# A change to a kernel

A Trainium2 kernel in raw Bass. Each change is traced through the code before it is run; then its result is given, and at the end why.

## The inputs

From the reference program:

~~~python
D_MODEL = 1024
BATCH = 1
SEQ = 256
DEPTH = 2
DEC_BATCH = 8
DEC_SEQ = 1
PAST_LEN = 2048
PAGE_SIZE = 128
N_A_LAYERS = DEPTH // 2
N_B_LAYERS = DEPTH - N_A_LAYERS
ML_HEADS = 4
ML_DK = 128
ML_DV = 256
ML_CHUNK = 128
ML_IN_W = 2 * ML_HEADS * ML_DK + 2 * ML_HEADS * ML_DV + 2 * ML_HEADS
ML_FORGET_BIAS = 3.0
M_INIT = -1e30
MLA_HEADS = 8
NOPE_DIM = 128
ROPE_DIM = 64
V_DIM = 128
Q_LORA = 384
KV_LORA = 256
ROPE_THETA = 10000.0
Q_BLOCK = 128
N_EXPERTS = 64
TOP_K = 8
N_GROUPS = 8
TOPK_GROUPS = 4
EXPERT_FF = 256
SHARED_FF = 256
ROUTED_SCALE = 2.5
EXPERT_BLOCK = 128
NORM_EPS = 1e-6
kernel_name = 'yoco_mlstm_mla_moe_adaln_step'
~~~

The reference program's inputs, by name, type and shape:

~~~text
x_prompt: float32 [1, 256, 1024]
x_sample: float32 [8, 1, 1024]
state_mlstm_C: float32 [1, 8, 4, 128, 256]
state_mlstm_n: float32 [1, 8, 4, 128]
state_mlstm_m: float32 [1, 8, 4]
cache_latent: float32 [160, 128, 256]
cache_krope: float32 [160, 128, 64]
page_table: int32 [8, 16]
c_prompt: float32 [1, 1024]
c_sample: float32 [8, 1024]
w_ada: float32 [2, 1024, 6144]
b_ada: float32 [2, 6144]
g_mix: float32 [2, 1024]
g_ffn: float32 [2, 1024]
w_mlstm_in: float32 [1, 1024, 3080]
b_mlstm_gates: float32 [1, 8]
g_mlstm_head: float32 [1, 1024]
w_mlstm_out: float32 [1, 1024, 1024]
w_ada_kv: float32 [1024, 2048]
b_ada_kv: float32 [2048]
g_kv_in: float32 [1024]
w_dkv: float32 [1024, 320]
g_kv_lat: float32 [256]
w_uk: float32 [256, 8, 128]
w_uv: float32 [256, 8, 128]
w_dq: float32 [1, 1024, 384]
g_q_lat: float32 [1, 384]
w_uq: float32 [1, 384, 1536]
w_mla_out: float32 [1, 1024, 1024]
w_router: float32 [2, 1024, 64]
b_router: float32 [2, 64]
w_exp_gate: float32 [2, 64, 1024, 256]
w_exp_up: float32 [2, 64, 1024, 256]
w_exp_down: float32 [2, 64, 256, 1024]
w_sh_gate: float32 [2, 1024, 256]
w_sh_up: float32 [2, 1024, 256]
w_sh_down: float32 [2, 256, 1024]
g_final: float32 [1024]
~~~

## The kernel

This version passes the check below. Parts that the changes do not touch are left out, as marked.

~~~python
from contextlib import ExitStack
import numpy as np
import concourse.bass as bass
from concourse import mybir
ALU = mybir.AluOpType
ACT = mybir.ActivationFunctionType
F32 = mybir.dt.float32
I32 = mybir.dt.int32
AX_X = mybir.AxisListType.X
P = 128
D = 1024
KC = D // P
TP = 256
TS = 8
T = TP + TS
TPAD = 3 * P
H = 4
DK, DV = 128, 256
L = 128
VA = DV + 1
AH = 8
NOPE, ROPE, VD = 128, 64, 128
QL, CL = 384, 256
PAGES, PAGE = 16, 128
E = 64
FF = 256
EPS = 1e-6
M_INIT = -1e30
NEG = -1e30
ROUTED_SCALE = 2.5
ATT_SCALE = float(NOPE + ROPE) ** -0.5
NMOD = 2 * 48 + 16
RING = 6
TILE = 2048
SLOTS = 64
MAXOVER = 32
NPAIR = (E + MAXOVER) // 2 + 2
C_ID, C_STRIU, C_TRIU, C_CAUS, C_ONES = 0, 128, 256, 384, 512
C_SEL = 640
C_IOTA = C_SEL + 4 * 128
C_COS = C_IOTA + 64
C_SIN = C_COS + T
C_ROT = C_SIN + T
C_VALID = C_ROT + 64
C_EPS = C_VALID + 3
C_SELF = C_EPS + 1
C_PMOD = C_SELF + 8
C_TOK = C_PMOD + 1
C_ROWS = C_TOK + 3
NCONST = C_ROWS + 36
# ... lines 51 to 81 left out
    def __init__(self, eng, sem, base=0):
        self.eng, self.sem, self.base, self.n = eng, sem, base, 0
    def step(self, ins):
        self.n += 1
        ins.then_inc(self.sem, 1)
        self.eng.wait_ge(self.sem, self.base + self.n)
    def mark(self, ins):
        self.n += 1
        ins.then_inc(self.sem, 1)
def rep(ap, axis, n):
    a = ap.unsqueeze(axis)
    shape = list(a.shape)
    shape[axis] = n
    return a.to_broadcast(shape)
def decoder_step(nc, a, outs):
    (y_p, y_s, o_pC, o_pn, o_pm, o_plat, o_pkr, o_sC, o_sn, o_sm, o_slat, o_skr) = outs
    ctx = ExitStack()
    with ctx:
        def sb(name, shape, dt=F32):
            return ctx.enter_context(nc.sbuf_tensor(name, shape, dt))
        NORM = {tag: n + 1 for n, tag in enumerate(("mix0", "head", "ffn0", "mix1", "lat", "ql", "ffn1", "fin"))}
        H_READY = {tag: n + 1 for n, tag in enumerate(("mix0", "ffn0", "kv", "mix1", "ffn1"))}
        VEC = {tag: n + 1 for n, tag in enumerate((
            "cs_rows", "zeros", "gate_abs", "rows_u", "rows_m", "mix_h",
            "cache_idx", "kr_raw", "lat_T", "kr_T", "ql_T", "q_rope", "y_T"))}
        PES = {tag: n + 1 for n, tag in enumerate((
            "gates", "nT_ps", "u_ps", "kr_rot", "lat_tok_ps"))}
        sems = {}
        def ev(name):
            if name not in sems:
                sems[name] = ctx.enter_context(nc.semaphore("s_" + name))
            return sems[name]
        h_rows = nc.dram_tensor("h_rows", [T, D], F32, kind="Internal").ap()
        slot_token = nc.dram_tensor("slot_token", [P * NPAIR, 1], I32, kind="Internal").ap()
        y_slots = nc.dram_tensor("y_slots", [SLOTS * (E + MAXOVER), D], F32, kind="Internal").ap()
        ps = ctx.enter_context(nc.psum_tensor("ps", [P, 8, 512], F32))
# ... lines 118 to 120 left out
        hT = sb("hT", [P, KC, TPAD])
# ... lines 122 to 130 left out
        small = sb("small", [P, 512])
# ... lines 132 to 138 left out
        ones = cst[:, C_ONES:C_ONES + P]
        eps_col = cst[:, C_EPS:C_EPS + 1]
        one_col = cst[:, C_ONES:C_ONES + 1]
        B_MIX, B_FFN, B_KV, B_FIN, B_HEAD, B_LAT, B_QL = 0, 16, 32, 40, 48, 56, 58
        def carve():
            at = [0]
            def take(*shape, parts=P, dt=F32):
                n = int(np.prod(shape))
                v = arena[0:parts, at[0]:at[0] + n]
                at[0] += n
                assert at[0] <= 26800, at[0]
                if dt is not F32:
                    v = v.bitcast(dt)
                if len(shape) > 1:
                    names = "abcd"[:len(shape)]
                    v = v.rearrange(f"p ({' '.join(names)}) -> p {' '.join(names)}",
                                    **{k: s for k, s in zip(names, shape)})
                return v
# ... lines 157 to 190 left out
        def tile_k(w, c0, n):
            return w.rearrange("(k p) n -> p k n", p=P)[:, :, c0:c0 + n]
        def slot(s, k, n):
            return ring[:, s, 0:k * n].rearrange("p (k n) -> p k n", k=k)
        w_in, w_out = a["w_mlstm_in"][0], a["w_mlstm_out"][0]
        ADA = [(a["w_ada"][r // 3], r % 3) if r < 6 else (a["w_ada_kv"], 0) for r in range(7)]
# ... lines 197 to 199 left out
        def shared_tiles(l):
            return [(tile_k(a["w_sh_gate"][l], 0, FF), KC, FF), (tile_k(a["w_sh_up"][l], 0, FF), KC, FF),
                    (a["w_sh_down"][l].rearrange("(k p) n -> p k n", p=P), 2, D)]
# ... lines 203 to 206 left out
        IN_AT = [KC + 3 * i for i in range(12)]
        OUT_AT = len(straight_a)
        straight_a += out_tiles + shared_tiles(0)
        N_A = len(straight_a)
        def ada_at(r, k):
            n = KC * r + k
            return n if n < KC else n + 1 + (n - KC) // 2 if n < KC + 24 else n + 12
        take = carve()
        shT = take(KC, T)
        hs = take(2, T)
        sgs = take(2, T)
# ... lines 218 to 226 left out
        cmp = take(E, parts=E)
# ... lines 228 to 274 left out
        def straight_b():
            uq = a["w_uq"][0].rearrange("(k p) n -> p k n", p=P)
            t = [(tile_k(a["w_dkv"], 0, 256), KC, 256), (tile_k(a["w_dkv"], 256, 64), KC, 64),
                 (tile_k(a["w_dq"][0], 0, 256), KC, 256), (tile_k(a["w_dq"][0], 256, 128), KC, 128)]
            t += [(uq[:, :, c:min(c + 576, 1536)], 3, min(576, 1536 - c)) for c in range(0, 1536, 576)]
            t += [(a["w_uk"].rearrange("(k p) h n -> p k (h n)", p=P), 2, AH * NOPE),
                  (a["w_uv"].rearrange("(k p) h n -> p k (h n)", p=P), 2, AH * VD)]
            t += [(tile_k(a["w_mla_out"][0], i * 256, 256), KC, 256) for i in range(4)]
            return t + shared_tiles(1)
        tiles_b = straight_b()
        N_B = len(tiles_b)
        sh_at = [N_A - 3, N_B - 3]
        B_SLOT = 2
        first_slot = [N_A % RING, (B_SLOT + N_B) % RING]
        assert first_slot[0] % 3 == 0 and first_slot[1] % 3 == 0
        def pair_slots(l, j, u):
            s = (first_slot[l] + 3 * u) % RING
            return (ring if j == 0 else ring_b)[:, s:s + 3, :]
# ... lines 293 to 304 left out
                def one(w, e):
                    return w[e] if isinstance(e, int) else w[bass.ds(e, 1)].rearrange("e p m -> p (e m)")
                def pair_tiles(j, es, wait):
                    for u in range(2):
                        v = pair_slots(l, j, u)
                        for x, w in enumerate((gate, up)):
                            wait("gu", j, u, x)
                            sp.dma_start(v[:, x, :], one(w, es[u])
                                         ).then_inc(ev(f"gu_in{l}_{j}"), 16)
                    for u in range(2):
                        wait("dn", j, u, 2)
                        sp.dma_start(pair_slots(l, j, u)[:, 2, :], one(down, es[u])
                                     ).then_inc(ev(f"dn_in{l}_{j}"), 16)
                def steady(i):
                    def wait(what, j, u, x):
                        if u == 0 and x in (0, 2):
                            sp.wait_ge(ev(f"{what}{l}"), i * 2 + j)
                    return wait
# ... lines 323 to 335 left out
            def first_a(what, j, u, x):
                if j == 0:
                    sp.wait_ge(ev("usedA"), N_A - RING + 3 * u + x + 1)
                elif what == "gu" and u == 0 and x == 0:
                    sp.wait_ge(ev("x_out"), KC)
                    sp.wait_ge(ev("stored"), 64)
# ... lines 342 to 349 left out
            def first_b(what, j, u, x):
                if j == 0:
                    sp.wait_ge(ev("usedB"), N_B - RING + 3 * u + x + 1)
                elif what == "gu" and u == 0 and x == 0:
                    sp.wait_ge(ev("x1_out"), KC)
                    sp.wait_ge(ev("stored1"), 64)
            experts(1, first_b)
        @block.scalar
        def _(act):
            A = nc.scalar
            chain = Chain(act, ev("act_steps"))
            def load(dst, src, what):
                act.dma_start(dst, src).then_inc(ev(what), 16)
# ... lines 363 to 381 left out
            def turn_out(r):
                act.wait_ge(ev("usedA"), ada_at(r, KC - 1) + 1)
                if r >= 2:
                    act.wait_ge(ev("mod_turned"), r - 1)
                A.activation(mod_rows[:, r % 2, :], ps[:, 7, :], ACT.Copy).then_inc(ev("mod_row"), 1)
            def norm_root(tag, bank, width, n, reps=1, cols=T):
                act.wait_ge(ev("norm_sum"), NORM[tag])
                for r in range(reps):
                    chain.mark(A.activation(rs[:, r, 0:cols], ps[:, bank + r, 0:cols], ACT.Ln, bias=eps_col,
                                            scale=1.0 / width))
                act.wait_ge(chain.sem, chain.n)
                A.activation(rs[:, 0:reps, 0:cols], rs[:, 0:reps, 0:cols], ACT.Exp, scale=-0.5
                             ).then_inc(ev("norm_rs"), 1)
# ... lines 395 to 432 left out
            def moe_act(l):
# ... lines 434 to 436 left out
                for t in range(3):
                    n = P if t < 2 else TS
                    act.wait_ge(ev("h_row_ps"), 3 * l + t + 1)
                    chain.step(A.activation(h_row[0:n, t, :].rearrange("r (k p) -> r k p", k=KC),
                                            ps[0:n, 1 + 2 * t:3 + 2 * t, :].rearrange("r a (p k) -> r k (a p)", k=KC),
                                            ACT.Copy))
                    act.dma_start(h_rows[t * P:t * P + n, :], h_row[0:n, t, :]).then_inc(ev("h_stored"), 16)
                for j in range(2):
                    if j == 0:
                        act.wait_ge(ev("used" + "AB"[l]), sh_at[l] + 1)
                    A.activation(sgs[:, j, :], ps[:, 3 + j, 0:T], ACT.Silu).then_inc(ev("sh_silu"), 1)
                act.wait_ge(ev("table"), 2 * l + 2)
                n = act.value_load(niter[0:1, l:l + 1], min_val=E // 4 + 1, max_val=(E + MAXOVER) // 4)
# ... lines 450 to 453 left out
                with act.Fori(0, n) as i:
                    for j in range(2):
                        act.wait_ge(ev(f"gu{l}"), i * 2 + (j + 2))
                        A.activation(sg[:, j, :], ps[:, 2 + j, 0:FF], ACT.Silu).then_inc(ev(f"silu{l}"), 1)
                        act.wait_ge(ev(f"hbT_ps{l}"), i * 2 + (j + 1))
                        A.activation(hbT[:, j, :], ps[:, 6, 0:2 * P], ACT.Copy).then_inc(ev(f"hbT{l}"), 1)
# ... lines 460 to 502 left out
            def cache_out(b, g):
                act.wait_ge(ev("c_turned"), b * 12 + (g + 1))
                dst = latcT[:, g // 4, (g % 4) * 512:(g % 4 + 1) * 512] if g < 8 else krcT[:, (g - 8) * 512:(g - 7) * 512]
                src = ps[:, g % 4, :] if g < 8 else ps[0:ROPE, g % 4, :]
                A.activation(dst, src, ACT.Copy).then_inc(ev("c_out_a"), 1)
            def seq_act(b, more):
                for g in (1, 3, 5, 7) if more else ():
                    cache_out(b + 1, g)
                act.wait_ge(ev("seq_vector"), b * 5 + 3)
                A.activation(pss, pss, ACT.Exp).then_inc(ev("s_exp"), 1)
                for g in (9, 11) if more else ():
                    cache_out(b + 1, g)
# ... lines 515 to 521 left out
            for h in range(AH):
                if h < AH - 1:
                    act.wait_ge(ev("o_ps"), h + 1)
                else:
                    act.wait_ge(ev("usedB"), 9)
                A.activation(hT[:, h, 0:T], ps[:, h % 2, 0:T], ACT.Copy).then_inc(ev("o_T"), 1)
            norm_root("ffn1", 2, D, 1)
            moe_act(1)
# ... lines 530 to 540 left out
        def _(pe):
            def mm(out, lhsT, rhs, start=True, stop=True):
                return nc.tensor.matmul(out, lhsT, rhs, start=start, stop=stop)
            def tr(out, in_, parts=P):
                return nc.tensor.matmul(out, in_, ident[0:parts, 0:parts], start=True, stop=True,
                                        is_transpose=True)
# ... lines 547 to 561 left out
            def norm_sum(tag, bank, src, groups=1):
                pe.wait_ge(ev("norm_sq"), NORM[tag])
                n = KC // groups
                for g in range(groups):
                    for c in range(n):
                        ins = mm(ps[:, bank + g, 0:T], ones, src[:, g * n + c, 0:T], c == 0, c == n - 1)
                ins.then_inc(ev("norm_sum"), 1)
            at = [0]
            def next_tile(k, n):
                q = at[0]
                at[0] += 1
                if q < N_A:
                    pe.wait_ge(ev(f"loadedA{q % RING}"), 16 * (q // RING + 1))
                    return slot(q % RING, k, n)
                q -= N_A
                s = (B_SLOT + q) % RING
                pe.wait_ge(ev(f"loadedB{s}"), 16 * (q // RING + 1))
                return slot(s, k, n)
            def turn_mod(r):
                pe.wait_ge(ev("mod_row"), r + 1)
                for q in range(4):
                    ins = mm(ps[:, 7, 36 * q:36 * q + 36], mod_rows[:, r % 2, q * P:(q + 1) * P],
                             cst[:, C_ROWS:C_ROWS + 36])
                ins.then_inc(ev("mod_turned"), 1)
            ada_next = [0]
            def ada(tiles):
                for _ in range(tiles):
                    r, k = divmod(ada_next[0], KC)
                    ada_next[0] += 1
                    assert at[0] == ada_at(r, k)
                    w = next_tile(1, 2048)
                    if r and k == 0:
                        pe.wait_ge(ev("mod_in"), r)
                    for g in range(4):
                        ins = mm(ps[32 * g:32 * g + 32, 7, :], csT[:, k, :], w[:, 0, g * 512:(g + 1) * 512],
                                 k == 0, k == KC - 1)
                    ins.then_inc(ev("usedA"), 1)
# ... lines 599 to 603 left out
            turn_mod(0)
            def projections(ph, tiles, rhs, free, between=0):
                m = 0
                for q in range(tiles):
                    w = next_tile(KC, 256)
                    for j in range(2):
                        if m >= 2:
# ... lines 611 to 613 left out
                        for k in range(KC):
                            ins = mm(ps[:, m % 2, 0:T], w[:, k, j * P:(j + 1) * P], rhs[:, k, 0:T],
                                     k == 0, k == KC - 1)
                        ins.then_inc(ev(("used" if j else "half") + ph), 1)
                        m += 1
                    ada(between)
            pe.wait_ge(ev("h_ready"), H_READY["mix0"])
            pe.wait_ge(ev("in_ml"), 64)
            for g in range(2):
                for k in range(KC):
                    ins = mm(ps[0:H, 4 + g, 0:T], wg[:, k, 4 * g:4 * g + 4], hT[:, k, 0:T], k == 0, k == KC - 1)
            ins.then_inc(ev("pe_done"), 1)
            tr(ps[:, 2, 300:332], nrow[0:H * TS, :], H * TS).then_inc(ev("pe_done"), 1)
            projections("A", 12, hT, "proj_out", between=2)
            pe.wait_ge(ev("proj_out"), 24)
            pe.wait_ge(ev("vec_done"), VEC["rows_u"])
# ... lines 630 to 640 left out
            for h in range(H):
# ... lines 642 to 666 left out
                for t in range(2):
# ... lines 668 to 672 left out
                    o = ps[:, 6, t * L:(t + 1) * L]
                    ins = mm(o, ones, smat[:, t, :], True, t == 0)
                    if t:
                        ins = mm(o, nb, qw, False, True)
                ins.then_inc(ev("head_tensor"), 1)
            pe.wait_ge(ev("seq_prod"), 1)
            mm(ps[:, 6, 256:256 + 2 * H * TS], ones, smp[:, 0:2, :]).then_inc(ev("seq_ps"), 1)
            pe.wait_ge(ev("seq_prod"), 2)
            pe.wait_ge(ev("head_vector"), 6 * H)
# ... lines 682 to 697 left out
                ins.then_inc(ev("s_qc"), 1)
                pe.wait_ge(ev("s_kone"), b + 1)
                for h in range(H):
                    if n >= 2:
                        pe.wait_ge(ev("s_cnew"), n - 1)
                    mm(ps[:, 3 + n % 2, 0:DV], k_one[:, h * P:(h + 1) * P], v_row[:, h * DV:(h + 1) * DV]
                       ).then_inc(ev("s_outer"), 1)
                    n += 1
            turn_mod(6)
            pe.wait_ge(ev("seq_prod"), 3)
            tr(ps[0:H * TS, 5, 0:P], smp[:, 4, :]).then_inc(ev("seq_ps"), 1)
            pe.wait_ge(ev("head_vector"), 6 * H - 1)
            tr(ps[0:H, 0, 0:P], small[:, 16:20]).then_inc(ev("seq_ps"), 1)
            norm_sum("head", 0, xn, H)
            pe.wait_ge(ev("vec_done"), VEC["mix_h"])
            projections("A", 4, hh, "x_out")
            norm_sum("ffn0", 2, xn)
            def moe_pe(l, ph):
                pe.wait_ge(ev("h_ready"), H_READY[f"ffn{l}"])
                pe.wait_ge(ev("in_router"), 64)
                for t in range(3):
                    for k in range(KC):
                        ins = mm(ps[:, 0, t * E:(t + 1) * E], hT[:, k, t * P:(t + 1) * P], wrt[:, l, k, :],
                                 k == 0, k == KC - 1)
                ins.then_inc(ev("logits"), 1)
                for t in range(3):
                    n = P if t < 2 else TS
                    for c in range(KC):
                        ins = tr(ps[0:n, 1 + 2 * t + c // 4, (c % 4) * P:(c % 4 + 1) * P], hT[:, c, t * P:t * P + n])
                    ins.then_inc(ev("h_row_ps"), 1)
                pe.wait_ge(ev("h_stored"), 48 * l + 48)
                for g in range(2):
                    w = next_tile(KC, FF)
                    for j in range(2):
                        for k in range(KC):
                            ins = mm(ps[:, 3 + 2 * g + j, 0:T], w[:, k, j * P:(j + 1) * P], hT[:, k, 0:T],
                                     k == 0, k == KC - 1)
                    ins.then_inc(ev("used" + ph), 1)
                pe.wait_ge(ev("mask"), 3 * l + 3)
                mask = rt[:, 7]
                striu = cst[:, C_STRIU:C_STRIU + P]
                for t in range(3):
                    for s in range(t + 1):
                        mm(ps[:, 0, (3 + t) * E:(4 + t) * E], striu if s == t else ones, mask[:, s, :], s == 0, s == t)
                for t in range(3):
                    ins = mm(ps[0:E, 7, 0:1], mask[:, t, :], ones[:, 0:1], t == 0, t == 2)
                ins.then_inc(ev("route_ps"), 1)
                pe.wait_ge(ev("route_in"), 2 * l + 1)
                mm(ps[:, 7, 72:72 + E], over[:, 0:P], striu[0:E, 0:E])
                mm(ps[0:E, 7, 136:137], cst[0:E, C_TRIU:C_TRIU + E], over[:, 0:1])
                mm(ps[0:1, 7, 137:138], over[:, 0:1], ones[0:E, 0:1]).then_inc(ev("route_ps"), 1)
                pe.wait_ge(ev("route_in"), 2 * l + 2)
                mm(ps[0:1, 3, 0:E], ones[0:E, 0:1], cmp).then_inc(ev("route_ps"), 1)
                pe.wait_ge(ev("sh_hidden"), l + 1)
                w = next_tile(2, D)
                for m in range(KC):
                    if m >= 2:
                        pe.wait_ge(ev("sh_out"), 8 * l + m - 1)
                    for k in range(2):
                        ins = mm(ps[:, 1 + m % 2, 0:T], w[:, k, m * P:(m + 1) * P], hs[:, k, :], k == 0, k == 1)
                    ins.then_inc(ev("sh_down" if m < KC - 1 else "used" + ph), 1)
                n = pe.value_load(niter[0:1, l:l + 1], min_val=E // 4 + 1, max_val=(E + MAXOVER) // 4)
                pe.wait_ge(ev("sh_out"), 8 * l + KC)
                pe.sem_inc(ev(f"xgT_ps{l}"), 1)
                pe.sem_inc(ev(f"gu{l}"), 1)
                pe.sem_inc(ev(f"dn{l}"), 1)
                def turn(j):
                    for c in range(KC):
                        ins = tr(ps[:, c // 4, (c % 4) * P:(c % 4 + 1) * P], xg[:, j, c * P:(c + 1) * P])
                    ins.then_inc(ev(f"xgT_ps{l}"), 1)
                pe.wait_ge(ev(f"gath{l}_0"), 16)
                pe.wait_ge(ev(f"xgT{l}"), 1)
                turn(0)
                with pe.Fori(0, n) as i:
                    for j in range(2):
                        pe.wait_ge(ev(f"xgT{l}"), i * 2 + (j + 2))
                        pe.wait_ge(ev(f"hb{l}"), i * 2 + (j + 1))
                        pe.wait_ge(ev(f"gu_in{l}_{j}"), i * 64 + 64)
                        nc.tensor.nop(nofuse=True)
                        for k in range(KC):
                            for u in range(2):
                                w = pair_slots(l, j, u)[:, 0:2, k * FF:(k + 1) * FF]
                                ins = mm(ps[u * SLOTS:(u + 1) * SLOTS, 2 + j, :].rearrange("p (x n) -> p x n", x=2),
                                         xgT[:, j, k, u * SLOTS:(u + 1) * SLOTS], w, k == 0, k == KC - 1)
# ... lines 782 to 813 left out
            pe.wait_ge(ev("h_ready"), H_READY["kv"])
            w = next_tile(KC, 256)
            for j in range(2):
                for k in range(KC):
                    ins = mm(ps[:, j, 0:T], w[:, k, j * P:(j + 1) * P], hkv[:, k, :], k == 0, k == KC - 1)
            ins.then_inc(ev("usedB"), 1)
            w = next_tile(KC, ROPE)
            for k in range(KC):
                ins = mm(ps[0:ROPE, 4, 0:T], w[:, k, :], hkv[:, k, :], k == 0, k == KC - 1)
            ins.then_inc(ev("usedB"), 1)
            def sum_chunks(tag, bank, src, n):
                pe.wait_ge(ev("norm_sq"), NORM[tag])
                for c in range(n):
                    ins = mm(ps[:, bank, 0:T], ones, src[:, c, :], c == 0, c == n - 1)
                ins.then_inc(ev("norm_sum"), 1)
            rot = cst[0:ROPE, C_ROT:C_ROT + ROPE]
# ... lines 830 to 834 left out
            for q in range(2):
                w = next_tile(KC, 256 - P * q)
                for j in range(2 - q):
                    for k in range(KC):
                        ins = mm(ps[:, m, 0:T], w[:, k, j * P:(j + 1) * P], hT[:, k, 0:T], k == 0, k == KC - 1)
                    m += 1
                ins.then_inc(ev("usedB"), 1)
# ... lines 842 to 852 left out
            for h in range(AH):
                if h % 3 == 0:
                    w = next_tile(3, 576 if h < 6 else 384)
                c0 = (h % 3) * (NOPE + ROPE)
                if h >= 2:
# ... lines 858 to 865 left out
                ins.then_inc(ev("usedB" if h % 3 == 2 or h == AH - 1 else "q_rope_ps"), 1)
            w = next_tile(2, AH * NOPE)
            pe.wait_ge(ev("lat_tok"), 4)
            for g in range(4):
# ... lines 870 to 891 left out
            def scores(n):
                t, nk = n // 4, P * (n // 4 + 1)
                if n >= 2:
                    pe.wait_ge(ev("unit_vector"), 4 * n - 7)
                for j in range(2):
                    h = 2 * (n % 4) + j
                    o = ps[:, n % 2, j * TP:j * TP + nk]
                    for c in range(2):
                        mm(o, qabs[:, c, h, t * P:(t + 1) * P], latT[:, c, 0:nk], c == 0, False)
                    ins = mm(o, qrope[:, h, t * P:(t + 1) * P], krT[:, 0:nk], False, True)
                ins.then_inc(ev("p_scores"), 1)
# ... lines 903 to 923 left out
            def turn_cache(b, u, groups):
                for g in groups:
                    pe.wait_ge(ev("c_out_d" if g % 2 == 0 else "c_out_a"), b * 6 + (g // 2 + 1))
                    nc.tensor.nop(nofuse=True)
                    for j in range(4):
                        t = 4 * (g % 4) + j
                        if g < 8:
                            ins = tr(ps[:, g % 4, j * P:(j + 1) * P], latc[:, u, t, (g // 4) * P:(g // 4 + 1) * P])
                        else:
                            ins = tr(ps[0:ROPE, g % 4, j * P:(j + 1) * P], krc[:, u, t, :])
                    ins.then_inc(ev("c_turned"), 1)
            def seq_pe(b, i, u, more):
# ... lines 936 to 954 left out
                pe.wait_ge(ev("seq_vector"), b * 5 + 2)
                mm(ps[:, 5, 128:136], ones[0:AH, :], att[0:AH, 8:16]).then_inc(ev("seq_tensor"), 1)
                if more:
                    turn_cache(b + 1, 1 - u, range(8, 12))
# ... lines 959 to 963 left out
                pe.wait_ge(ev("seq_vector"), b * 5 + 4)
                mm(ps[:, 5, 136:144], ones, att[:, 16:24])
                pe.wait_ge(ev("att_row"), b + 1)
                nc.tensor.nop(nofuse=True)
# ... lines 968 to 976 left out
            seq_pe(7, 3, 1, False)
            w = next_tile(2, AH * VD)
            pe.wait_ge(ev("seq_vector"), 5 * TS)
            for h in range(AH):
# ... lines 981 to 985 left out
            pe.wait_ge(ev("o_T"), AH)
            projections("B", 4, hT, "x1_out")
            norm_sum("ffn1", 2, xn)
            moe_pe(1, "B")
# ... lines 990 to 999 left out
        def _(dve):
            V = nc.vector
# ... lines 1002 to 1024 left out
            def square(tag, dst, src):
                V.tensor_tensor(dst, src, src, ALU.mult).then_inc(ev("norm_sq"), 1)
            def normalise(tag):
                dve.wait_ge(ev("norm_rs"), NORM[tag])
                step(V.tensor_tensor(xn[:, :, :], xT[:, :, :], rep(rs[:, 0, :], 1, KC), ALU.mult))
            def modulate(tag, dst, gain, shift, scale):
                step(V.scalar_tensor_tensor(out=amod[:, :, :], in0=modT[:, scale:scale + KC, :], scalar=1.0,
                                            in1=rep(colB[:, gain:gain + KC], 2, 9), op0=ALU.add, op1=ALU.mult))
                for c in range(KC):
                    ch.mark(V.tensor_scalar(dst[:, c, 0:TP], xn[:, c, 0:TP], amod[:, c, 0:1],
                                            modT[:, shift + c, 0:1], ALU.mult, ALU.add))
                step(V.tensor_tensor(dst[:, :, TP:T], xn[:, :, TP:T], amod[:, :, 1:9], ALU.mult))
                V.tensor_tensor(dst[:, :, TP:T], dst[:, :, TP:T], modT[:, shift:shift + KC, 1:9], ALU.add
                                ).then_inc(ev("h_ready"), 1)
# ... lines 1039 to 1041 left out
            def mod_add(r):
                dve.wait_ge(ev("mod_turned"), r + 1)
                V.tensor_tensor(modT[:, 16 * r:16 * r + 16, :].rearrange("p (g q) n -> p g q n", g=4),
                                ps[:, 7, 0:144].rearrange("p (q g n) -> p g q n", q=4, g=4),
                                rep(colA[:, 16 * r:16 * r + 16].rearrange("p (g q) -> p g q", g=4), 3, 9), ALU.add
                                ).then_inc(ev("mod_in"), 1)
            normalise("mix0")
            mod_add(0)
            dve.wait_ge(ev("mod_in"), 1)
            modulate("mix0", hT, B_MIX, 0, 8)
            dve.wait_ge(ev("pe_done"), PES["gates"])
            dve.wait_ge(ev("in_ml"), 64)
            step(V.tensor_scalar(gr[:, 0, 0:TP], ps[0:H, 4, 0:TP], small[0:H, 0:1], None, ALU.add))
            ch.mark(V.tensor_scalar(rowsS[:, 1, :], ps[0:H, 4, TP:T], small[0:H, 0:1], None, ALU.add))
            ch.mark(V.tensor_scalar(gr[:, 4, 0:TP], ps[0:H, 5, 0:TP], small[0:H, 1:2], None, ALU.add))
            step(V.tensor_scalar(rowsS[:, 5, :], ps[0:H, 5, TP:T], small[0:H, 1:2], None, ALU.add))
            ch.mark(V.scalar_tensor_tensor(out=rowsS[:, 2, :], in0=rowsS[:, 5, :], scalar=-1.0, in1=rowsS[:, 5, :],
                                           op0=ALU.mult, op1=ALU.max))
# ... lines 1060 to 1066 left out
            step(V.scalar_tensor_tensor(out=cur, in0=gr[:, 4, 0:TP].rearrange("p (t n) -> p t n", t=2), scalar=0.0,
                                        in1=gr[:, 3, 0:TP].rearrange("p (t n) -> p t n", t=2),
                                        op0=ALU.min, op1=ALU.subtract))
            def scan_rows(op, at):
                s = 1
                while s < L:
                    step(V.tensor_tensor(scan[:, :, 1 - at, 64:192], scan[:, :, at, 64:192],
                                         scan[:, :, at, 64 - s:192 - s], op))
                    at, s = 1 - at, 2 * s
                return at
# ... lines 1077 to 1090 left out
            step(V.tensor_tensor(m_rows[:, 0, :], M_rows[:, 0, :], b_rows[:, 0, :], ALU.add))
            step(V.tensor_copy(small[0:H, 2:3], m_rows[:, 0, L - 1:L]))
            step(V.tensor_scalar(M_rows[:, 1, :], scan[:, 1, at, 64:192], small[0:H, 2:3], None, ALU.max))
            step(V.tensor_tensor(m_rows[:, 1, :], M_rows[:, 1, :], b_rows[:, 1, :], ALU.add))
            step(V.scalar_tensor_tensor(out=rowsS[:, 6, :], in0=rowsS[:, 5, :], scalar=0.0, in1=rowsS[:, 4, :],
                                        op0=ALU.min, op1=ALU.subtract))
            step(V.tensor_tensor(rowsS[:, 7, :], rowsS[:, 6, :], rowsS[:, 0, :], ALU.add))
            step(V.tensor_tensor(rowsS[:, 8, :], rowsS[:, 7, :], rowsS[:, 1, :], ALU.max))
# ... lines 1099 to 1103 left out
            dve.wait_ge(ev("pe_done"), PES["u_ps"])
            step(V.tensor_copy(small[:, 4:12], ps[:, 3, 0:8]))
            ch.mark(V.memset(v_tok[:, :, :, DV:VA], 1.0))
            mod_add(3)
# ... lines 1108 to 1120 left out
            for h in range(H):
# ... lines 1122 to 1124 left out
                if h:
                    dve.wait_ge(ev("head_tensor"), 3 * h)
                ch.mark(V.tensor_scalar(wmat[:, 0, :], ps[:, 0, 0:L], small[:, 4 + h:5 + h], 0.0,
                                        ALU.subtract, ALU.max))
                V.tensor_scalar(wmat[:, 1, :], ps[:, 0, L:2 * L], small[:, 8 + h:9 + h], 0.0,
                                ALU.subtract, ALU.max).then_inc(ev("head_vector"), 1)
                step(V.tensor_copy(small[:, 12:13], ps[:, 1, L - 1:L]))
                V.tensor_tensor(qw, projT[:, h, L:2 * L], ps[:, 1, 0:L], ALU.mult).then_inc(ev("head_vector"), 1)
                dve.wait_ge(ev("head_scalar"), 3 * h + 1)
# ... lines 1134 to 1139 left out
                step(V.tensor_copy(c1, ps[:, 3, 0:VA]))
                V.tensor_scalar(nb, ones, c1[:, DV:VA], None, ALU.mult).then_inc(ev("head_vector"), 1)
                mem = xn[:, 2 * (h % 4):2 * (h % 4) + 2, :].rearrange("p c n -> p (c n)")[:, 0:VA]
                step(V.scalar_tensor_tensor(out=mem, in0=c1, scalar=small[:, 12:13], in1=ps[:, 4, 0:VA],
                                            op0=ALU.mult, op1=ALU.add))
                V.tensor_copy(small[:, 16 + h:17 + h], mem[:, DV:VA]).then_inc(ev("head_vector"), 1)
                dve.wait_ge(ev("head_scalar"), 3 * h + 2)
                dve.wait_ge(ev("head_tensor"), 3 * h + 3)
# ... lines 1148 to 1202 left out
            dve.wait_ge(ev("seq_ps"), 4)
            V.tensor_copy(small[0:H, 32:32 + P], ps[0:H, 0, 0:P]).then_inc(ev("n_rows"), 1)
            dve.wait_ge(ev("head_vector"), 6 * H)
            dve.wait_ge(ev("mem_stored"), 16 * H)
# ... lines 1207 to 1219 left out
            ins.then_inc(ev("vec_done"), 1)
            def add_gated(ph, half0, used0, gate, free):
                for m in range(KC):
                    dve.wait_ge(ev(("used" if m % 2 else "half") + ph), (used0 if m % 2 else half0) + m // 2 + 1)
                    o = ps[:, m % 2, :]
                    ch.mark(V.scalar_tensor_tensor(out=xT[:, m, 0:TP], in0=o[:, 0:TP], scalar=modT[:, gate + m, 0:1],
                                                   in1=xT[:, m, 0:TP], op0=ALU.mult, op1=ALU.add))
                    V.tensor_tensor(small[:, 200 + m * 8:208 + m * 8], o[:, TP:T], modT[:, gate + m, 1:9], ALU.mult
                                    ).then_inc(ev(free), 1)
                dve.wait_ge(ev(free), KC)
                step(V.tensor_tensor(xT[:, :, TP:T], xT[:, :, TP:T],
                                     small[:, 200:264].rearrange("p (c b) -> p c b", b=8), ALU.add))
            mod_add(6)
            dve.wait_ge(ev("mod_in"), 7)
            add_gated("A", 12, OUT_AT, 16, "x_out")
            square("ffn0", xn[:, :, :], xT[:, :, :])
            def moe_dve(l, ph):
                k0 = 48 * l
                ch.mark(V.memset(hT[:, :, T:TPAD], 0.0))
                normalise(f"ffn{l}")
                modulate(f"ffn{l}", hT, B_FFN + 8 * l, k0 + 24, k0 + 32)
                e3 = lambda r: rt[:, r]
                g3 = lambda v: v.rearrange("p t (g n) -> p t g n", n=8)
# ... lines 1243 to 1256 left out
                    ch.mark(V.match_replace(gmk[:, t, :], gs8[:, t, :], gsx[:, t, :], 3e38))
                dve.wait_ge(ch.sem, ch.n)
                step(V.tensor_scalar(gsx[:, :, 0:8], gmk[:, :, 0:8], 3e38, None, ALU.is_equal))
                ch.mark(V.tensor_scalar(gs8[:, :, :], gsx[:, :, 0:8], -1.0, -NEG, ALU.add, ALU.mult))
                step(V.tensor_tensor(g3(e3(3)), g3(e3(2)), rep(gsx[:, :, 0:8], 3, 8), ALU.mult))
                step(V.tensor_tensor(g3(e3(3)), g3(e3(3)), rep(gs8, 3, 8), ALU.add))
                for t in range(3):
                    ch.mark(V.max(key8[:, t, :], rt[:, 3, t, :]))
                dve.wait_ge(ch.sem, ch.n)
                for t in range(3):
                    ch.mark(V.match_replace(rt[:, 4, t, :], key8[:, t, :], rt[:, 3, t, :], 3e38))
                dve.wait_ge(ch.sem, ch.n)
                step(V.tensor_scalar(e3(5), e3(4), 3e38, None, ALU.is_equal))
                for t in range(3):
                    V.tensor_scalar(rt[:, 7, t, :], rt[:, 5, t, :], cst[:, C_VALID + t:C_VALID + t + 1], None, ALU.mult
                                    ).then_inc(ev("mask"), 1)
                step(V.tensor_tensor(e3(6), e3(5), e3(1), ALU.mult))
                step(V.tensor_reduce(wsum[:, 0, :], e3(6), AX_X, ALU.add))
                step(V.reciprocal(wsum[:, 0, :], wsum[:, 0, :]))
                for t in range(3):
                    ch.mark(V.tensor_scalar(rt[:, 6, t, :], rt[:, 6, t, :], wsum[:, 0, t:t + 1], ROUTED_SCALE,
                                            ALU.mult, ALU.mult))
                dve.wait_ge(ev("route_ps"), 3 * l + 1)
                oc = over[:, P:P + 2]
                step(V.tensor_copy(oc[:, 0:1], ps[0:E, 7, 0:1]))
                step(V.tensor_scalar(oc[:, 1:2], oc[:, 0:1], float(SLOTS), None, ALU.is_gt))
                for j in range(2, 5):
                    step(V.scalar_tensor_tensor(out=oc[:, 1:2], in0=oc[:, 0:1], scalar=float(SLOTS * j), in1=oc[:, 1:2],
                                                op0=ALU.is_gt, op1=ALU.add))
                V.tensor_scalar(over[:, 0:P], ones[0:E, :], oc[:, 1:2], None, ALU.mult).then_inc(ev("route_in"), 1)
                dve.wait_ge(ev("used" + ph), sh_at[l] + 2)
                dve.wait_ge(ev("sh_silu"), 2 * l + 2)
                ch.mark(V.tensor_tensor(hs[:, 0, :], sgs[:, 0, :], ps[:, 5, 0:T], ALU.mult))
                V.tensor_tensor(hs[:, 1, :], sgs[:, 1, :], ps[:, 6, 0:T], ALU.mult).then_inc(ev("sh_hidden"), 1)
                dve.wait_ge(ev("route_ps"), 3 * l + 2)
                step(V.tensor_copy(oc[:, 0:1], ps[0:E, 7, 136:137]))
                V.tensor_scalar(cmp, cst[0:E, C_IOTA:C_IOTA + E], oc[:, 0:1], None, ALU.is_ge).then_inc(ev("route_in"), 1)
                nf = small[0:1, 400:401]
                step(V.tensor_scalar(nf, ps[0:1, 7, 137:138], 1.0, 3.0, ALU.max, ALU.add))
                step(V.tensor_copy(niter[0:1, l:l + 1], nf))
                step(V.tensor_scalar(niter[0:1, l:l + 1], niter[0:1, l:l + 1], 2, None, ALU.arith_shift_right))
                V.tensor_scalar(niter[0:1, l:l + 1], niter[0:1, l:l + 1], E // 4, None, ALU.add
                                ).then_inc(ev("table"), 1)
                iota3 = rep(cst[:, C_IOTA:C_IOTA + E], 1, 3)
                pos = ps[:, 0, 3 * E:6 * E].rearrange("p (t e) -> p t e", t=3)
                ch.mark(V.tensor_scalar(rt[:, 8, 0, :], cst[:, C_IOTA:C_IOTA + E], float(SLOTS), 1.0, ALU.mult, ALU.add))
                step(V.tensor_tensor(rt[:, 8, 1, :], ps[:, 7, 72:72 + E], cst[:, C_IOTA:C_IOTA + E], ALU.subtract))
                step(V.tensor_scalar(rt[:, 8, 1, :], rt[:, 8, 1, :], float(E - 1), float(SLOTS), ALU.add, ALU.mult))
                step(V.tensor_scalar(e3(9), pos, float(SLOTS), None, ALU.is_ge))
                step(V.tensor_tensor(e3(9), e3(9), rep(rt[:, 8, 1, :], 1, 3), ALU.mult))
                step(V.tensor_tensor(e3(9), e3(9), pos, ALU.add))
                step(V.tensor_tensor(e3(9), e3(9), rep(rt[:, 8, 0, :], 1, 3), ALU.add))
                step(V.tensor_tensor(e3(9), e3(9), e3(7), ALU.mult))
                for t in range(3):
                    ch.mark(V.max(key8[:, t, :], rt[:, 9, t, :]))
                dve.wait_ge(ch.sem, ch.n)
                step(V.tensor_scalar(place_f, key8, -1.0, None, ALU.add))
                step(V.tensor_copy(code_i, place_f))
                step(V.tensor_scalar(r_i, code_i, P - 1, None, ALU.bitwise_and))
                step(V.tensor_scalar(b_i, code_i, 7, None, ALU.arith_shift_right))
                step(V.scalar_tensor_tensor(out=place_f, in0=r_i, scalar=float(NPAIR), in1=b_i, op0=ALU.mult, op1=ALU.add))
                V.tensor_copy(place_i, place_f).then_inc(ev("place"), 1)
                dve.wait_ge(ev("route_ps"), 3 * l + 3)
                step(V.tensor_scalar(small[0:1, 264:264 + E], ps[0:1, 3, 0:E], float(E - 1), None, ALU.min))
                V.tensor_copy(blk_e[0:1, l, :], small[0:1, 264:264 + E]).then_inc(ev("table"), 1)
                for m in range(KC):
                    if m < KC - 1:
                        dve.wait_ge(ev("sh_down"), 7 * l + m + 1)
                    else:
                        dve.wait_ge(ev("used" + ph), sh_at[l] + 3)
                    V.tensor_copy(shT[:, m, :], ps[:, 1 + m % 2, 0:T]).then_inc(ev("sh_out"), 1)
                for t in range(3):
                    for k in range(8):
                        step(V.scalar_tensor_tensor(out=rt[:, 10, t, :], in0=rt[:, 9, t, :], scalar=key8[:, t, k:k + 1],
                                                    in1=rt[:, 6, t, :], op0=ALU.is_equal, op1=ALU.mult,
                                                    accum_out=w8[:, t, k:k + 1]))
                dve.wait_ge(ev("table"), 2 * l + 2)
                n = dve.value_load(niter[0:1, l:l + 1], min_val=E // 4 + 1, max_val=(E + MAXOVER) // 4)
                dve.sem_inc(ev(f"hb{l}"), 2)
                dve.sem_inc(ev(f"xgT{l}"), 1)
                xg_cols = lambda j: xgT[:, j].rearrange("p c n -> p (c n)")
                xg_ps = ps[:, 0:2, :].rearrange("p a n -> p (a n)")
                dve.wait_ge(ev(f"xgT_ps{l}"), 2)
                V.tensor_copy(xg_cols(0), xg_ps).then_inc(ev(f"xgT{l}"), 1)
                with dve.Fori(0, n) as i:
                    for j in range(2):
                        dve.wait_ge(ev(f"silu{l}"), i * 2 + (j + 1))
                        V.tensor_tensor(hb[:, j, :].rearrange("r (k p) -> r k p", k=2),
                                        sg[:, j, :].rearrange("r (p k) -> r k p", k=2),
                                        ps[:, 2 + j, FF:2 * FF].rearrange("r (p k) -> r k p", k=2), ALU.mult
                                        ).then_inc(ev(f"hb{l}"), 1)
                        dve.wait_ge(ev(f"xgT_ps{l}"), i * 2 + (j + 3))
                        V.tensor_copy(xg_cols(1 - j), xg_ps).then_inc(ev(f"xgT{l}"), 1)
                for q in range(24):
                    t, k = divmod(q, 8)
                    n_t = P if t < 2 else TS
# ... lines 1353 to 1386 left out
            dve.wait_ge(ev("h_ready"), H_READY["kv"])
            modulate("mix1", hT, B_MIX + 8, 48, 56)
            cos, sin = cst[0:ROPE, C_COS:C_COS + T], cst[0:ROPE, C_SIN:C_SIN + T]
            raw, sq = nq[:, 0], nq[:, 1]
            def raw_and_squares(tag, n):
                for c in range(n):
                    step(V.tensor_copy(raw[:, c, :], ps[:, c, 0:T]))
                V.tensor_tensor(sq[:, 0:n, :], raw[:, 0:n, :], raw[:, 0:n, :], ALU.mult).then_inc(ev("norm_sq"), 1)
# ... lines 1395 to 1452 left out
            def cache_out(b, g):
                dve.wait_ge(ev("c_turned"), b * 12 + (g + 1))
                dst = latcT[:, g // 4, (g % 4) * 512:(g % 4 + 1) * 512] if g < 8 else krcT[:, (g - 8) * 512:(g - 7) * 512]
                src = ps[:, g % 4, :] if g < 8 else ps[0:ROPE, g % 4, :]
                V.tensor_copy(dst, src).then_inc(ev("c_out_d"), 1)
            SEQ_STEPS = 5
# ... lines 1459 to 1513 left out
        def _(pool):
            def store(dst, src, what):
                pool.dma_start(dst, src).then_inc(ev(what), 16)
# ... lines 1517 to 1541 left out
            pool.wait_ge(ev("n_rows"), 2)
            store(o_pn[0, 0], small[0:H, 32:32 + P], "stored")
            def moe_pool(l):
                pool.wait_ge(ev("place"), l + 1)
# ... lines 1546 to 1553 left out
                pool.wait_ge(ev("idx"), 16 * l + 16)
                pool.wait_ge(ev("h_stored"), 48 * l + 48)
                def gather(u, b, count):
                    nc.gpsimd.tensor_copy(gidx[:, u:u + 1], idx_all[:, bass.ds(b, 1)]).then_inc(ev(f"gidx{l}"), 1)
                    pool.wait_ge(ev(f"gidx{l}"), count)
                    nc.gpsimd.nop(nofuse=True)
                    nc.gpsimd.indirect_dma_start(
                        out=xg[:, u, :], out_offset=None, in_=h_rows,
                        in_offset=bass.IndirectOffsetOnAxis(ap=gidx[:, u:u + 1], axis=0)).then_inc(ev(f"gath{l}_{u}"), 16)
# ... lines 1563 to 1611 left out
_INS = ["x_prompt", "x_sample", "state_mlstm_C", "state_mlstm_n", "state_mlstm_m", "cache_latent", "cache_krope",
# ... lines 1613 to 1616 left out
_OUTS = [(1, TP, D), (TS, 1, D), (1, 1, H, DK, DV), (1, 1, H, DK), (1, 1, H), (1, TP, CL), (1, TP, ROPE),
         (1, TS, H, DK, DV), (1, TS, H, DK), (1, TS, H), (TS, 1, CL), (TS, 1, ROPE)]
def kernel(**inputs):
# ... lines 1620 to 1626 left out
    for name in _INS + ["consts"]:
        v = _np.ascontiguousarray(given[name])
        arrays[f"in_{name}_dram"] = v
        args[name] = nc.dram_tensor(f"in_{name}_dram", v.shape, _mybir.dt.from_np(v.dtype), kind="ExternalInput").ap()
    outs = [nc.dram_tensor(f"out_{i}_dram", shape, F32, kind="ExternalOutput").ap() for i, shape in enumerate(_OUTS)]
# ... lines 1632 to 1635 left out
~~~

## The check

Each version is built for the chip and then run in the instruction-level simulator with its race detector on. The run must end, and the outputs must be finite and agree with the reference within bounds. A version can fail by a data race, a semaphore race, a deadlock, NaN or inf, wrong values, a read of memory that it has not written, or a refusal by the build. The simulator fills memory that was never written with NaN and refuses most reads of bytes that still belong to an earlier tile.

## Change 1, to the kernel above

~~~diff
--- before.py
+++ after.py
@@ -725,14 +725,6 @@
                     for c in range(KC):
                         ins = tr(ps[0:n, 1 + 2 * t + c // 4, (c % 4) * P:(c % 4 + 1) * P], hT[:, c, t * P:t * P + n])
                     ins.then_inc(ev("h_row_ps"), 1)
-                pe.wait_ge(ev("h_stored"), 48 * l + 48)
-                for g in range(2):
-                    w = next_tile(KC, FF)
-                    for j in range(2):
-                        for k in range(KC):
-                            ins = mm(ps[:, 3 + 2 * g + j, 0:T], w[:, k, j * P:(j + 1) * P], hT[:, k, 0:T],
-                                     k == 0, k == KC - 1)
-                    ins.then_inc(ev("used" + ph), 1)
                 pe.wait_ge(ev("mask"), 3 * l + 3)
                 mask = rt[:, 7]
                 striu = cst[:, C_STRIU:C_STRIU + P]
@@ -747,7 +739,15 @@
                 mm(ps[0:E, 7, 136:137], cst[0:E, C_TRIU:C_TRIU + E], over[:, 0:1])
                 mm(ps[0:1, 7, 137:138], over[:, 0:1], ones[0:E, 0:1]).then_inc(ev("route_ps"), 1)
                 pe.wait_ge(ev("route_in"), 2 * l + 2)
-                mm(ps[0:1, 3, 0:E], ones[0:E, 0:1], cmp).then_inc(ev("route_ps"), 1)
+                mm(ps[0:1, 7, 144:144 + E], ones[0:E, 0:1], cmp).then_inc(ev("route_ps"), 1)
+                pe.wait_ge(ev("h_stored"), 48 * l + 48)
+                for g in range(2):
+                    w = next_tile(KC, FF)
+                    for j in range(2):
+                        for k in range(KC):
+                            ins = mm(ps[:, 3 + 2 * g + j, 0:T], w[:, k, j * P:(j + 1) * P], hT[:, k, 0:T],
+                                     k == 0, k == KC - 1)
+                    ins.then_inc(ev("used" + ph), 1)
                 pe.wait_ge(ev("sh_hidden"), l + 1)
                 w = next_tile(2, D)
                 for m in range(KC):
@@ -1284,10 +1284,6 @@
                     step(V.scalar_tensor_tensor(out=oc[:, 1:2], in0=oc[:, 0:1], scalar=float(SLOTS * j), in1=oc[:, 1:2],
                                                 op0=ALU.is_gt, op1=ALU.add))
                 V.tensor_scalar(over[:, 0:P], ones[0:E, :], oc[:, 1:2], None, ALU.mult).then_inc(ev("route_in"), 1)
-                dve.wait_ge(ev("used" + ph), sh_at[l] + 2)
-                dve.wait_ge(ev("sh_silu"), 2 * l + 2)
-                ch.mark(V.tensor_tensor(hs[:, 0, :], sgs[:, 0, :], ps[:, 5, 0:T], ALU.mult))
-                V.tensor_tensor(hs[:, 1, :], sgs[:, 1, :], ps[:, 6, 0:T], ALU.mult).then_inc(ev("sh_hidden"), 1)
                 dve.wait_ge(ev("route_ps"), 3 * l + 2)
                 step(V.tensor_copy(oc[:, 0:1], ps[0:E, 7, 136:137]))
                 V.tensor_scalar(cmp, cst[0:E, C_IOTA:C_IOTA + E], oc[:, 0:1], None, ALU.is_ge).then_inc(ev("route_in"), 1)
@@ -1317,8 +1313,12 @@
                 step(V.scalar_tensor_tensor(out=place_f, in0=r_i, scalar=float(NPAIR), in1=b_i, op0=ALU.mult, op1=ALU.add))
                 V.tensor_copy(place_i, place_f).then_inc(ev("place"), 1)
                 dve.wait_ge(ev("route_ps"), 3 * l + 3)
-                step(V.tensor_scalar(small[0:1, 264:264 + E], ps[0:1, 3, 0:E], float(E - 1), None, ALU.min))
+                step(V.tensor_scalar(small[0:1, 264:264 + E], ps[0:1, 7, 144:144 + E], float(E - 1), None, ALU.min))
                 V.tensor_copy(blk_e[0:1, l, :], small[0:1, 264:264 + E]).then_inc(ev("table"), 1)
+                dve.wait_ge(ev("used" + ph), sh_at[l] + 2)
+                dve.wait_ge(ev("sh_silu"), 2 * l + 2)
+                ch.mark(V.tensor_tensor(hs[:, 0, :], sgs[:, 0, :], ps[:, 5, 0:T], ALU.mult))
+                V.tensor_tensor(hs[:, 1, :], sgs[:, 1, :], ps[:, 6, 0:T], ALU.mult).then_inc(ev("sh_hidden"), 1)
                 for m in range(KC):
                     if m < KC - 1:
                         dve.wait_ge(ev("sh_down"), 7 * l + m + 1)
~~~

### Trace

1. The hunks, in order.
- PE, first hunk: removes the wait on `h_stored` and the gate/up matmuls into banks 3 to 6, with their two `used` increments, from before the `mask` wait.
- PE, second hunk: moves the `cmp` matmul from bank 3, columns 0:64, to bank 7, columns 144:208. The `h_stored` wait and the gate/up loop follow it.
- DVE, first hunk: removes the waits on `used` and `sh_silu`, the two `hs` multiplies and the `sh_hidden` increment from before the `route_ps` 3l+2 wait.
- DVE, second hunk: reads `ps[0:1, 7, 144:144 + E]` in place of bank 3, and puts the `hs` block after the `blk_e` copy.

2. Shapes and space in bank 7. Existing columns are 0, 72:136, 136 and 137; the new ones are 144:208, inside 512. The operands are `ones[0:E, 0:1]` and `cmp` [64, 64], so the output is [1, 64] fp32, which is legal. The start flag clears written-bits of bank 7, quadrant 0, but not data. No matmul there is mid-accumulation: the count group `ps[0:E, 7, 0:1]` closed at t = 2. The values at 72:138 survive.

3. Do the moved waits form a cycle? For l = 0, PE needs `mask` 3, `route_in` 1 and `route_in` 2. In the printed lines DVE gives them after waits on `norm_rs`, `route_ps` 1 and `route_ps` 2, all earlier on PE. PE then gives `route_ps` 3, and waits for `h_stored` 48, which ACT starts after `h_row_ps` 1, 2, 3. Gate/up gives `used` sh_at+1 and +2. ACT's Silus give `sh_silu` 2, and DVE gives `sh_hidden` 1. DVE's `table` 2 now precedes its `used` wait, and ACT asks for `table` only after its Silus. No cycle appears; for l = 1 the thresholds shift to `mask` 6, `route_in` 3 and 4, and `h_stored` 96. Parts of moe_act, moe_dve, moe_pe and moe_pool are left out.

4. Weight tiles. `next_tile` is called in the same order: gate, up, down. No call sits in the routing matmuls, so slots and `loaded` counts stay right. The `used` increments keep their order too.

5. Banks 3 to 6. Gate/up overwrites the row transposes, which ACT reads before storing. The `h_stored` wait moved with the writer, so that closes. Silu reads banks 3 and 4 after `used` sh_at+1, while PE fills 5 and 6. DVE reads 5 and 6 after sh_at+2. DVE's position reads touch bank 0 and the slot reads bank 7, neither being a gate/up bank.

6. `hs` and the chain. Both multiplies precede the down matmuls through `sh_hidden`. The first is only marked, but the Trainium skill gives VectorE a strict FIFO, and the second carries the increment. The later `step` calls count the mark, so the chain total holds. DVE waits for `sh_down` only after giving `sh_hidden`. The down matmuls write banks 1 and 2, after `h_stored`.

7. Who else uses bank 7 when the moved matmul runs? PE is released by `pe.wait_ge(ev("route_in"), 2 * l + 2)`, and that increment rides on DVE's write of `cmp`. DVE's next instructions are:
`step(V.tensor_scalar(nf, ps[0:1, 7, 137:138], 1.0, 3.0, ALU.max, ALU.add))`
and, a few later,
`step(V.tensor_tensor(rt[:, 8, 1, :], ps[:, 7, 72:72 + E], ...))`.
Both read bank 7, including quadrant 0. PE at the same stage writes `ps[0:1, 7, 144:144 + E]`, also bank 7, quadrant 0.

8. Is there an edge between them? DVE's next wait on PE is `dve.wait_ge(ev("route_ps"), 3 * l + 3)`, after `place_i`, later than both reads. PE has no wait on `table` or the chain before the matmul; its only gate is `route_in`, signalled before the reads. So neither the `nf` read nor the 72:136 read is ordered with the write. The old target, bank 3, had no reader then, because `sh_silu` had been awaited before `cmp`.

9. Do disjoint columns save it? The Trainium skill's page on PSUM says a TensorE write and a VectorE read in the same bank and quadrant collide even at different addresses, and that guarding goes by bank and quadrant. Columns 144:208 against 137 or 72:136 are therefore no protection. The small `nf` read starts right after the releasing instruction, close to PE's matmul, and the 72:136 read spans all quadrants.

10. The other new read, `ps[0:1, 7, 144:144 + E]`, follows `route_ps` 3l+3 and is ordered after its writer. PE is then in banks 3 to 6, so that read is clean.

11. Weighing. Values, counts and waits hold on the printed lines. The one fault is the unordered bank 7 pair, first met at l = 0: PE's `cmp` matmul against DVE's `nf` and slot-base reads. The forecast is a data race of the PSUM bank kind. The remaining doubt is whether the detector judges by bank or only by bytes; by bytes alone the version would be clean.

Verdict before the run: it fails with a data race (chance of passing: 21 in 100).

### Result

The version failed with a data race.

~~~text
PsumBankConflict: PSUM bank conflict (core 0): PE WRITE(ps) and the earlier DVE READ(ps) both use PSUM bank 7, partitions 0-31, and nothing orders them: the earlier instruction is DVE instruction #326 and engine PE is only synchronized with DVE instructions through #325.
Prior Instruction I-4542 : DVE TensorScalarPtr out=[dt.float32@small_set+400:[[512, 1], [1, 1]]] in=[dt.float32@ps_set+3721:[[4096, 1], [1, 1]], 1, 3] op0=AluOpType.max reverse0=False op1=AluOpType.add reverse1=False apply_transpose=False is_tensor_scalar_addr=False is_scalar_tensor_tensor=False is_tensor_tensor_scan=False negate_second_output=False  update:S[s_dve_steps]++1
Current Instruction I-2214 :  PE Matmult wait:S[s_route_in]>=2 out=[dt.float32@ps_set+3728:[[4096, 1], [1, 64]]] in=[dt.float32@arena_set+5956:[[26800, 64], [1, 64]], dt.float32@cst_set+512:[[1860, 64], [1, 1]]] start_tensor_calc=True stop_tensor_calc=True tile_size=(64, 32) tile_position=(0, 0)  update:S[s_route_ps]++1
~~~

## Trying a fix

Steps 7 and 8 found this. `I-2214` is PE's `cmp` matmul, released at `s_route_in` 2; `I-4542`, DVE #326, is the `nf` read of column 137. The slot-base read of 72:136 has the same slip. Both reads must complete before `route_in` is signalled.

~~~diff
--- before.py
+++ after.py
@@ -1287,7 +1287,8 @@
                 dve.wait_ge(ev("route_ps"), 3 * l + 2)
                 step(V.tensor_copy(oc[:, 0:1], ps[0:E, 7, 136:137]))
-                V.tensor_scalar(cmp, cst[0:E, C_IOTA:C_IOTA + E], oc[:, 0:1], None, ALU.is_ge).then_inc(ev("route_in"), 1)
                 nf = small[0:1, 400:401]
                 step(V.tensor_scalar(nf, ps[0:1, 7, 137:138], 1.0, 3.0, ALU.max, ALU.add))
+                step(V.tensor_tensor(rt[:, 8, 1, :], ps[:, 7, 72:72 + E], cst[:, C_IOTA:C_IOTA + E], ALU.subtract))
+                V.tensor_scalar(cmp, cst[0:E, C_IOTA:C_IOTA + E], oc[:, 0:1], None, ALU.is_ge).then_inc(ev("route_in"), 1)
                 step(V.tensor_copy(niter[0:1, l:l + 1], nf))
                 step(V.tensor_scalar(niter[0:1, l:l + 1], niter[0:1, l:l + 1], 2, None, ALU.arith_shift_right))
@@ -1297,5 +1298,4 @@
                 pos = ps[:, 0, 3 * E:6 * E].rearrange("p (t e) -> p t e", t=3)
                 ch.mark(V.tensor_scalar(rt[:, 8, 0, :], cst[:, C_IOTA:C_IOTA + E], float(SLOTS), 1.0, ALU.mult, ALU.add))
-                step(V.tensor_tensor(rt[:, 8, 1, :], ps[:, 7, 72:72 + E], cst[:, C_IOTA:C_IOTA + E], ALU.subtract))
                 step(V.tensor_scalar(rt[:, 8, 1, :], rt[:, 8, 1, :], float(E - 1), float(SLOTS), ALU.add, ALU.mult))
                 step(V.tensor_scalar(e3(9), pos, float(SLOTS), None, ALU.is_ge))
~~~

Each moved read is a `step`, so DVE has waited for it before the `cmp` write raises `route_in`. Their inputs are ready at `route_ps` 3l+2, and the number of chain increments is unchanged. The mark on `rt[:, 8, 0, :]` is still covered by the next `step`. No wait on another engine is added or moved, so no cycle arises. The remaining risk is a second fault from the later gate/up block, resting on left-out lines. Chance of passing: 86 in 100.

The patched version passed the check.

The run confirms that, with both bank 7 reads ahead of the `cmp` increment, the check passes, though the patched version was not run on a chip. It cures the fault and gives up the overlap of those reads with PE's `cmp` matmul. "Both reads must complete before `route_in` is signalled" is too strong: a PE wait for `place` at l + 1 before that matmul would also cover both reads.

## Why change 1 failed

The deciding rule is the checker's, and the Trainium skill's PSUM page agrees: accesses of two engines are kept apart by bank and quadrant, not by address.

The `nf` line also stands in the original kernel, where the `cmp` matmul wrote bank 3 and PE was in no bank 7 access at that time.

A chip can meet this fault: that page says overlapping accesses raise `PSUM_COLLISION` and colliding reads return wrong data. Whether these two overlap in time on a chip was not tested.

The trace in hindsight. The forecast was right. Steps 7 and 8 decided it, and step 9 rightly refused disjoint columns as protection. The result settles the doubt in step 11, since the checker judges by bank and partitions, and it confirms l = 0 through the wait for `route_in` at 2. In step 3, "all earlier on PE" does not hold for `norm_rs`: ACT raises it in `norm_root`, after PE's `norm_sum`. Step 3 rested partly on left-out lines of the moe functions; the patched version, which keeps the moved blocks, passed, so the order it traced does not deadlock in the simulator.

To carry over. When a TensorE output moves to another PSUM bank, list every VectorE or ScalarE access of that bank and of a quadrant that the matmul writes, first those issued after the increment that releases the matmul. Disjoint columns order nothing, and each such access has to be ordered before or after the matmul by waits. The wait that releases the matmul serves only for accesses that are known to be complete when its increment is raised.
